# A change to a kernel

A Trainium2 kernel in Tile for eight cores. Each change is traced through the code before it is run; then its result is given, and at the end why.

## The inputs

From the reference program:

~~~python
D_MODEL = 1024
BATCH = 1
SEQ = 256
DEPTH = 1
MIX_WIDTH = D_MODEL
ATT_HEADS = 8
ATT_HEAD_DIM = 64
IDX_HEADS = 8
IDX_DIM = 64
TOPK_MAX = 256
RET_HEADS = 4
RET_QK_DIM = 128
RET_V_DIM = 128
ROPE_THETA = 10000.0
Q_BLOCK = 128
RET_CHUNK = 128
PEER_HEADS = 8
PEER_NKEYS = 128
PEER_KEY_DIM = 256
PEER_HALF = PEER_KEY_DIM // 2
PEER_TOPK = 16
N_EXPERTS = PEER_NKEYS * PEER_NKEYS
N_MOD = 6
EPS = 1e-6
IN_SPLITS = (ATT_HEADS * ATT_HEAD_DIM, ATT_HEADS * ATT_HEAD_DIM, ATT_HEADS * ATT_HEAD_DIM,
             IDX_HEADS * IDX_DIM, IDX_DIM, IDX_HEADS,
             RET_HEADS * RET_QK_DIM, RET_HEADS * RET_QK_DIM, RET_HEADS * RET_V_DIM, RET_HEADS * RET_V_DIM)
IN_COLS = (3 * ATT_HEADS * ATT_HEAD_DIM + IDX_HEADS * IDX_DIM + IDX_DIM + IDX_HEADS
           + 2 * RET_HEADS * RET_QK_DIM + 2 * RET_HEADS * RET_V_DIM)
kernel_name = "hymba_dsa_retnet_peer_adaln"
_drawn_inputs = setup_float32
def setup_float32(seed: int = 0) -> dict:
    key = jax.random.key(0)
    ks = jax.random.split(key, 13)
    f = jnp.float32
    d = D_MODEL
    nrm = jax.random.normal
    return {
        "x": nrm(ks[0], (BATCH, SEQ, d), f),
        "c": nrm(ks[1], (BATCH, d), f),
        "w_ada": nrm(ks[2], (DEPTH, d, N_MOD * d), f) * (0.5 * d ** -0.5),
        "b_ada": 0.01 * nrm(ks[3], (DEPTH, N_MOD * d), f),
        "norm_mix_g": 1.0 + 0.01 * nrm(ks[4], (DEPTH, d), f),
        "w_in": nrm(ks[5], (DEPTH, d, IN_COLS), f) * d ** -0.5,
        "w_out": nrm(ks[6], (DEPTH, MIX_WIDTH, d), f) * MIX_WIDTH ** -0.5,
        "norm_ffn_g": 1.0 + 0.01 * nrm(ks[7], (DEPTH, d), f),
        "w_pq": nrm(ks[8], (DEPTH, d, PEER_HEADS * PEER_KEY_DIM), f) * d ** -0.5,
        "sub_keys": nrm(ks[9], (DEPTH, PEER_HEADS, 2, PEER_NKEYS, PEER_HALF), f) * PEER_HALF ** -0.5,
        "u_emb": nrm(ks[10], (DEPTH, N_EXPERTS, d), f) * d ** -0.5,
        "v_emb": nrm(ks[11], (DEPTH, N_EXPERTS, d), f) * PEER_HEADS ** -0.5,
        "norm_final_g": 1.0 + 0.01 * nrm(ks[12], (d,), f),
    }
def setup_float32(seed=0):
    import zlib
    import numpy as np
    out = dict(_drawn_inputs(seed))
    spreads = {}
    factors = {'b_ada': 4.701, 'norm_mix_g': 8.0, 'norm_ffn_g': 26.604, 'norm_final_g': 33.309}
    for name, (base, spread) in spreads.items():
        noise = np.random.default_rng([zlib.crc32(name.encode()), seed]).standard_normal(out[name].shape)
        drawn = base * np.exp(spread * noise) if base else spread * noise
        out[name] = __import__('jax').numpy.asarray(drawn.astype(out[name].dtype))
    for name, factor in factors.items():
        out[name] = (out[name] * factor).astype(out[name].dtype)
    return out
def setup_inputs():
    return {k: jnp.asarray(v).astype(jnp.bfloat16) for k, v in setup_float32(0).items()}
~~~

## The kernel

This version passes the check below. Parts that the changes do not touch are left out, as marked.

~~~python
import numpy as np
import ml_dtypes
import concourse.bass as bass
import concourse.tile as tile
from concourse import mybir
from contextlib import ExitStack
DEBUG = False
DUMPS = []
F32 = mybir.dt.float32
BF = mybir.dt.bfloat16
U32 = mybir.dt.uint32
ALU = mybir.AluOpType
ACT = mybir.ActivationFunctionType
AX = mybir.AxisListType
GROUPS = [list(range(8))]
EPS = 1e-6
NEG = -3e38
C8 = ("core_a", "core_b", "hbm")
def input_shard_spec():
    return {
        "c": (None, C8),
        "w_ada": (None, C8, None),
        "w_pq": (None, None, C8),
        "sub_keys": (None, C8, None, None, None),
        "u_emb": (None, C8, None),
        "v_emb": (None, C8, None),
    }
def _tables():
    f = np.float32
    pos = np.arange(256, dtype=f)[:, None]
    inv_a = (1.0 / (f(10000.0) ** (np.arange(0, 64, 2, dtype=f) / f(64)))).astype(f)
    inv_r = (1.0 / (f(10000.0) ** np.linspace(0.0, 1.0, 64, dtype=f))).astype(f)
    aa, ar = pos * inv_a[None], pos * inv_r[None]
    def tl(m):
        return m.reshape(2, 128, -1).transpose(1, 0, 2).reshape(128, -1).astype(f)
    p = np.arange(128)
    ta = np.concatenate([tl(np.cos(aa)), tl(np.sin(aa)), tl(-np.sin(aa))], axis=1)
    tr = np.concatenate([tl(np.cos(ar)), tl(np.sin(ar)), tl(-np.sin(ar))], axis=1)
    lg = np.log(f(1.0) - f(2.0) ** (f(-5.0) - np.arange(4, dtype=f))).astype(f)
    d = (np.arange(256)[None, :] - np.arange(256)[:, None]).astype(f)
    dt = np.where(d[None] >= 0, np.exp(lg[:, None, None] * np.maximum(d, 0)[None]), 0.0)
    dt = (dt * 128.0 ** -0.5).astype(f).reshape(4 * 256, 256)
    nca = np.zeros((8, 2, 2, 16, 128), f)
    s = np.arange(256)
    for r in range(8):
        for a in range(2):
            for q in range(16):
                row = np.where(s > 128 * a + 16 * r + q, f(-1e30), -s.astype(f) * f(1e-30))
                nca[r, 0, a, q] = row[:128]
                nca[r, 1, a, q] = row[128:]
    bm = (p[:, None] // 16 == np.arange(8)[None]).astype(f)
    tb = np.concatenate([np.tile(np.arange(128), (128, 1)), bm], axis=1).astype(ml_dtypes.bfloat16)
    return ta, tr, dt, nca.reshape(512, 128), tb, np.eye(128).astype(ml_dtypes.bfloat16)
def kernel(tc, ins, outs):
    nc = tc.nc
    V, S, G, T, SY = nc.vector, nc.scalar, nc.gpsimd, nc.tensor, nc.sync
    ta_np, tr_np, dt_np, nca_np, tb_np, id_np = _tables()
    ta_d = nc.inline_tensor(ta_np, name="ta_tab")
    tr_d = nc.inline_tensor(tr_np, name="tr_tab")
    dt_d = nc.inline_tensor(dt_np, name="decay_tab")
    nca_d = nc.inline_tensor(nca_np, name="causal_tab")
    tb_d = nc.inline_tensor(tb_np, name="tb_tab")
    id_d = nc.inline_tensor(id_np, name="id_tab")
    es = ExitStack()
    pool = es.enter_context(tc.tile_pool(name="sb", bufs=1))
    wk = es.enter_context(tc.tile_pool(name="wk", bufs=2))
    pg = es.enter_context(tc.tile_pool(name="pg", bufs=8, space=bass.MemoryType.PSUM))
    share = {"act": "wada", "bd": "hhl", "AB": "wo", "gR": "un", "gsrc": "wZ", "ysrc": "xt", "yR": "wXY", "W": "wpqx",
             "oa": "h2a", "junk": "ut", "scr": "vt", "cand": "rel", "gex": "dcy", "sc2": "xo",
             "u1": "xt", "XW": "wpqx", "xT": "un", "u2": "wZ", "u3": "hhl", "u4": "wXY", "warm": "h2", "bmE": "rqz", "iotaE": "rqi"}
    def sb(shape, dtype, name):
        return pool.tile(shape, dtype, name=name, tag=share.get(name, name))
    def ps(shape, dtype=F32):
        return pg.tile(shape, dtype, name="pgt", tag="g")
    def dump(name, ap, dtype=F32):
        if not DEBUG:
            return
        h = nc.dram_tensor("dbg_" + name, list(ap.shape), dtype)
        DUMPS.append("dbg_" + name)
        SY.dma_start(out=h[:], in_=ap)
    def after(load, gate):
        tc.add_manual_dep(load.ins, gate.ins.name,
                          mybir.DependencyInfo(mybir.DependencyClass.Sync, mybir.DependencyReason.DATA), reason="gate")
    n_ex = [0]
    def exchange_n(pairs, pattern, kind, sizes=None):
        n_ex[0] += 1
        with tc.collective(replica_groups=GROUPS, shared_outs=[d for d, _ in pairs], sems=1, stream=n_ex[0]) as cc:
            (recv,) = cc.sems
            inc = 0
            for dst, src in pairs:
                inc += cc.remote_dma_broadcast_einops(dst, src, remote_sem=recv, sizes=sizes, **{kind: pattern})
            cc.wait_inc(recv, inc, acquire=[d for d, _ in pairs])
    def exchange(dst, src, pattern, kind, sizes=None):
        exchange_n([(dst, src)], pattern, kind, sizes)
    es.enter_context(tc.manual_schedule(engines={mybir.EngineType.PE, mybir.EngineType.Activation, mybir.EngineType.DVE,
                                                 mybir.EngineType.SP}))
    def bc(ap, n):
        return ap.unsqueeze(2).to_broadcast([128, ap.shape[1], n])
    x = ins["x"]
    pid = nc.sync.partition_id()
    hd = pid // 2
    par = pid % 2
    win_v = ins["w_in"][0].rearrange("(k p) n -> p k n", p=128)
    wXY = sb([128, 8, 321], BF, "wXY")
    wZ = sb([128, 8, 512], BF, "wZ")
    c_sb = sb([128, 1], BF, "c_sb")
    S.dma_start(out=c_sb[:], in_=ins["c"][0, :].rearrange("(p k) -> p k", k=1))
    wada = sb([128, 6144], BF, "wada")
    def load_ada(i, E=SY):
        return E.dma_start(out=wada[:, 1024 * i:1024 * i + 1024], in_=ins["w_ada"][0, :, 1024 * i:1024 * i + 1024])
    load_ada(0)
    load_ada(1)
    idb = sb([128, 128], BF, "idb")
    identb = idb[:]
    G.dma_start(out=identb, in_=id_d[:])
    rows = sb([72, 128], BF, "rows")
    G.dma_start(out=rows[0:48, :], in_=ins["b_ada"][0, :].rearrange("(j p) -> j p", p=128))
    for i, n in enumerate(("norm_mix_g", "norm_ffn_g")):
        G.dma_start(out=rows[48 + 8 * i:56 + 8 * i, :], in_=ins[n][0, :].rearrange("(k p) -> k p", p=128))
    G.dma_start(out=rows[64:72, :], in_=ins["norm_final_g"][:].rearrange("(k p) -> k p", p=128))
    S.dma_start(out=wXY[:, :, 0:64], in_=win_v[:, :, 2048:2112])
    nc.scalar.preload_act_table_set("natural_log_exp_and_others")
    def load_cols(w, dst, off, n):
        return SY.dma_start(out=w[:, :, dst:dst + n], in_=win_v[:, :, bass.ds(off, n)])
    load_cols(wXY, 64, 1536 + pid * 64, 64)
    xt = sb([128, 2, 1024], BF, "xt")
    for a in range(2):
        SY.dma_start(out=xt[:, a, :], in_=x[0, 128 * a:128 * a + 128, :])
    load_cols(wXY, 128, 2112 + pid, 1)
    ta = sb([128, ta_np.shape[1]], F32, "ta")
    cosA = ta[:, 0:64].rearrange("p (a f) -> p a f", a=2)
    sinA = ta[:, 64:128].rearrange("p (a f) -> p a f", a=2)
    nsinA = ta[:, 128:192].rearrange("p (a f) -> p a f", a=2)
    onesb = sb([128, 128], BF, "onesb")
    V.memset(onesb[:], 1.0)
    warm = sb([128, 512], BF, "warm")
    V.memset(warm[:], 0.0)
    c44 = sb([128, 1], F32, "c44")
    V.memset(c44[:], 44.0)
    one32 = sb([128, 1], F32, "one32")
    V.memset(one32[:], 1.0)
    def warm_up(n, rhs=None):
        rhs = warm[:] if rhs is None else rhs
        wp_ = ps([128, 512])
        for _ in range(n):
            T.matmul(wp_[:], onesb[:], rhs, start=True, stop=True)
    warm_up(9)
    ce = sb([128, 4], F32, "ce")
    V.tensor_scalar(out=ce[:, 0:1], in0=c_sb[:], scalar1=-1.0, scalar2=44.0, op0=ALU.mult, op1=ALU.min)
    S.activation(out=ce[:, 1:2], in_=ce[:, 0:1], func=ACT.Exp)
    S.activation(out=ce[:, 2:3], in_=ce[:, 1:2], func=ACT.Ln, bias=1.0)
    S.activation(out=ce[:, 3:4], in_=ce[:, 2:3], func=ACT.Exp, scale=-1.0)
    V.tensor_tensor(out=ce[:, 0:1], in0=ce[:, 3:4], in1=c_sb[:], op=ALU.mult)
    c_hl = sb([128, 2], BF, "c_hl")
    V.tensor_copy(out=c_hl[:, 0:1], in_=ce[:, 0:1])
    V.tensor_tensor(out=c_hl[:, 1:2], in0=ce[:, 0:1], in1=c_hl[:, 0:1], op=ALU.subtract)
    def mod_mm(lo, n):
        mp_ = ps([128, n, 2])
        for j in range(n):
            T.matmul(mp_[:, j, :], wada[:, 128 * (lo + j):128 * (lo + j) + 128], c_hl[:], start=True, stop=True)
        return mp_
    def mod_send(mp_, dst, n, name):
        mo = sb([128, n], F32, name)
        op = V.tensor_reduce(out=mo[:], in_=mp_[:], axis=AX.X, op=ALU.add)
        exchange(dst[:, 0:8, :], mo[:], "R p j -> S p R j", "repeat")
        return op
    mA = sb([128, 9, 16], F32, "mA")
    mB = sb([128, 9, 32], F32, "mB")
    gs = sb([128, 3, 8], F32, "gs")
    gateA = mod_send(mod_mm(0, 16), mA, 16, "moA")
    warm_up(3)
    rp = ps([128, 72], BF)
    T.transpose(rp[:], rows[:], identb[0:72, 0:72])
    V.tensor_copy(out=mA[:, 8, 0:8], in_=rp[:, 0:8])
    V.tensor_scalar(out=mA[:, 8, 8:16], in0=rp[:, 8:16], scalar1=1.0, scalar2=None, op0=ALU.add)
    V.tensor_copy(out=gs[:].rearrange("p i k -> p (i k)"), in_=rp[:, 48:72])
    V.tensor_copy(out=mB[:, 8, :], in_=rp[:, 16:48])
    V.tensor_scalar(out=mB[:, 8, 16:24], in0=rp[:, 32:40], scalar1=1.0, scalar2=None, op0=ALU.add)
    ident_t = sb([128, 128], F32, "ident_t")
    ident = ident_t[:]
    V.tensor_copy(out=ident, in_=identb)
    after(SY.dma_start(out=ta[:], in_=ta_d[:]), gateA)
    for dst, off in ((129, pid * 64), (193, 512 + pid * 64), (257, 1024 + pid * 64)):
        load_cols(wXY, dst, off, 64)
    load_cols(wZ, 0, 2120 + hd * 128, 128)
    load_cols(wZ, 128, 2632 + hd * 128, 128)
    tr = sb([128, tr_np.shape[1]], F32, "tr")
    SY.dma_start(out=tr[:], in_=tr_d[:])
    nca = sb([64, 128], F32, "nca")
    SY.dma_start(out=nca[:], in_=nca_d[bass.ds(pid * 64, 64), :])
    hhl = sb([128, 2, 8, 256], BF, "hhl")
    scr = sb([128, 5120], F32, "scr")
    ht = scr[:, 0:2048].rearrange("p (k t) -> p k t", k=8)
    def scratch(o, *dims):
        n = int(np.prod(dims))
        v_ = scr[:, o:o + n]
        if len(dims) == 1:
            return v_
        names = "abcd"[:len(dims)]
        return v_.rearrange(f"p ({' '.join(names)}) -> p {' '.join(names)}", **dict(zip(names, dims)))
    sel = sb([128, 32], F32, "sel")
    V.tensor_reduce(out=sel[:], in_=identb.rearrange("p (g t) -> p t g", g=4), axis=AX.X, op=ALU.add)
    sel2 = sb([128, 2, 64], F32, "sel2")
    V.memset(sel2[:], 0.0)
    for i in range(2):
        V.tensor_copy(out=sel2[:, i, 32 * i:32 * i + 32], in_=sel[:])
    modA = sb([128, 16], F32, "modA")
    V.tensor_reduce(out=modA[:], in_=mA[:].rearrange("p r j -> p j r"), axis=AX.X, op=ALU.add)
    A1 = sb([128, 8], F32, "A1")
    V.tensor_tensor(out=A1[:], in0=modA[:, 8:16], in1=gs[:, 0, :], op=ALU.mult)
    shl = sb([128, 2, 8], BF, "shl")
    V.tensor_copy(out=shl[:, 0, :], in_=modA[:, 0:8])
    V.tensor_tensor(out=shl[:, 1, :], in0=modA[:, 0:8], in1=shl[:, 0, :], op=ALU.subtract)
    XW = sb([128, 2, 8, 129], BF, "XW")
    ss = sb([128, 2], F32, "ss")
    rs = sb([128, 2], F32, "rs")
    junk = sb([128, 2, 1024], BF, "junk")
    xT = sb([128, 8, 256], BF, "xT")
    shw = ps([128, 129])
    def shift_rows(c0, c1):
        for k in range(8):
            for i in range(2):
                T.matmul(shw[:, c0:c1], shl[:, i, k:k + 1].to_broadcast([128, 128]), wXY[:, k, c0:c1],
                         start=k == 0 and i == 0, stop=k == 7 and i == 1)
    def xw_lo(k, E):
        E.scalar_tensor_tensor(out=XW[:, 1, k, 0:128], in0=wXY[:, k, 0:128], scalar=A1[:, k:k + 1],
                               in1=XW[:, 0, k, 0:128], op0=ALU.mult, op1=ALU.subtract)
    xTp = [ps([128, 8, 128], BF) for _ in range(2)]
    def x_transpose(a):
        for k in range(8):
            T.transpose(xTp[a][:, k, :], xt[:, a, 128 * k:128 * k + 128], identb)
    x_transpose(0)
    shift_rows(0, 128)
    x_transpose(1)
    for k in range(8):
        if k in (1, 4, 6):
            V.tensor_scalar(out=XW[:, 0, k, 0:128], in0=wXY[:, k, 0:128], scalar1=A1[:, k:k + 1], scalar2=None,
                            op0=ALU.mult)
        else:
            S.activation(out=XW[:, 0, k, 0:128], in_=wXY[:, k, 0:128], func=ACT.Identity, scale=A1[:, k:k + 1])
        xw_lo(k, V)
        if k == 3:
            V.tensor_copy(out=xT[:, :, 0:128], in_=xTp[0][:])
    for a in range(2):
        S.activation(out=junk[:, a, :], in_=xt[:, a, :], func=ACT.Square, accum_out=ss[:, a:a + 1])
    wiw = sb([128, 8], F32, "wiw")
    V.tensor_tensor(out=wiw[:], in0=wXY[:, :, 128], in1=A1[:], op=ALU.mult)
    V.tensor_copy(out=XW[:, 0, :, 128], in_=wiw[:])
    V.tensor_tensor(out=XW[:, 1, :, 128], in0=wiw[:], in1=XW[:, 0, :, 128], op=ALU.subtract)
    V.tensor_copy(out=xT[:, :, 128:256], in_=xTp[1][:])
    S.activation(out=rs[:], in_=ss[:], func=ACT.Ln, scale=1.0 / 1024, bias=EPS)
    S.activation(out=rs[:], in_=rs[:], func=ACT.Exp, scale=-0.5)
    pX = ps([128, 2, 129])
    for a in range(2):
        for n, (i, k) in enumerate([(0, k) for k in range(8)] + [(1, k) for k in (0, 1, 2, 3, 4, 5, 6, 7)]):
            T.matmul(pX[:, a, :], xT[:, k, 128 * a:128 * a + 128], XW[:, i, k, :], start=n == 0, stop=n == 15)
        if a == 0:
            shift_rows(128, 129)
    shws = scratch(3648, 129)
    S.copy(out=shws, in_=shw[:])
    pXs = scratch(4160, 2, 129)
    rX = scratch(3072, 2, 129)
    for a in range(2):
        V.scalar_tensor_tensor(out=pXs[:, a, :], in0=pX[:, a, :], scalar=rs[:, a:a + 1], in1=shws, op0=ALU.mult,
                               op1=ALU.add)
    for a in range(2):
        V.tensor_copy(out=rX[:, a, 128:129], in_=pXs[:, a, 128:129])
    dg = sb([128, 2, 128], F32, "dg")
    one_f = sb([128, 128], F32, "one_f")
    G.memset(one_f[:], 1.0)
    for a in range(2):
        G.tensor_scalar(out=dg[:, a, :], in0=ident, scalar1=rs[:, a:a + 1], scalar2=None, op0=ALU.mult)
    Rp = ps([128, 2, 128])
    for a in range(2):
        T.matmul(Rp[:, a, :], one_f[:], dg[:, a, :], start=True, stop=True)
    R = sb([128, 256], F32, "R")
    S.copy(out=R[:], in_=Rp[:].rearrange("p a t -> p (a t)"))
    def rope(E, dst, src, cos, sin, nsin, f, o):
        g = src.shape[-1] // (2 * f)
        n = 4 * g * f
        t1 = scr[:, o:o + n].rearrange("p (a c) -> p a c", a=2)
        t2 = scr[:, o + n:o + 2 * n].rearrange("p (a c) -> p a c", a=2)
        def grp(v_):
            return v_.rearrange("p a (c f) -> p a c f", f=f)
        def half(v_, h):
            w_ = v_.rearrange("p a (g h f) -> p a g h f", h=2, f=f)
            return w_[:, :, :, h, :] if g > 1 else w_[:, :, 0, h, :]
        def tab(v_):
            return v_.unsqueeze(2).to_broadcast([128, 2, g, f]) if g > 1 else v_
        E.tensor_tensor(out=grp(t1), in0=grp(src), in1=cos.unsqueeze(2).to_broadcast([128, 2, 2 * g, f]), op=ALU.mult)
        E.tensor_tensor(out=half(t2, 0), in0=half(src, 1), in1=tab(nsin), op=ALU.mult)
        E.tensor_tensor(out=half(t2, 1), in0=half(src, 0), in1=tab(sin), op=ALU.mult)
        E.tensor_tensor(out=dst, in0=t1, in1=t2, op=ALU.add)
    qiT = sb([65, 8, 2, 16], F32, "qiT")
    kiT = sb([64, 2, 128], F32, "kiT")
    rope(V, rX[:, :, 64:128], pXs[:, :, 64:128], cosA, sinA, nsinA, 32, 2048)
    def h_t(k):
        V.scalar_tensor_tensor(out=ht[:, k, :], in0=xT[:, k, :], scalar=A1[:, k:k + 1], in1=R[:], op0=ALU.mult,
                               op1=ALU.mult)
        S.activation(out=ht[:, k, :], in_=ht[:, k, :], func=ACT.Identity, bias=modA[:, k:k + 1])
        if k % 4 == 3:
            G.tensor_copy(out=hhl[:, 0, k, :], in_=ht[:, k, :])
        else:
            S.copy(out=hhl[:, 0, k, :], in_=ht[:, k, :])
    def h_lo(k, E):
        E.tensor_tensor(out=hhl[:, 1, k, :], in0=ht[:, k, :], in1=hhl[:, 0, k, :], op=ALU.subtract)
    def project(dst, w, c0, n, i, shared=False, ks=range(8)):
        for k in ks:
            for a in range(2):
                T.matmul(dst(a), hhl[:, i, k, 128 * a:128 * a + 128], w[:, k, c0:c0 + n],
                         start=k == 0 and i == 0 and (a == 0 or not shared),
                         stop=k == 7 and i == 1 and (a == 1 or not shared))
    pY = ps([128, 2, 192])
    pYa = lambda a: pY[:, a, :]
    tq = ps([128, 2, 128])
    for a in range(2):
        T.transpose(tq[0:65, a, :], rX[:, a, 64:129], ident)
    gateQ = S.copy(out=qiT[:].rearrange("q s a t -> q a s t"), in_=tq[0:65].rearrange("q a (s t) -> q a s t", s=8))
    qiR = sb([65, 8, 32], F32, "qiR")
    exchange(qiR[:], qiT[:].rearrange("q s a t -> q s (a t)"), "R q S f -> S q R f", "rearrange")
    rope(G, rX[:, :, 0:64], pXs[:, :, 0:64], cosA, sinA, nsinA, 32, 2304)
    for k in range(8):
        h_t(k)
        if k == 1:
            tk_ = ps([64, 2, 128])
            for a in range(2):
                T.transpose(tk_[:, a, :], rX[:, a, 0:64], ident)
            S.copy(out=kiT[:], in_=tk_[:])
    for k in range(8):
        h_lo(k, G)
    project(pYa, wXY, 129, 192, 0, True, range(2))
    pQ = [ps([128, 256]) for _ in range(2)]
    pQa = lambda a: pQ[a][:]
    rqz = sb([128, 2, 2, 256], F32, "rqz")
    rq = rqz[:, 0]
    rZ = rqz[:, 1]
    rqi = sb([128, 2, 2, 256], F32, "rqi")
    rqT = rqi[:, 0]
    inn = rqi[:, 1]
    cosR = tr[:, 0:128].rearrange("p (a f) -> p a f", a=2)
    sinR = tr[:, 128:256].rearrange("p (a f) -> p a f", a=2)
    nsinR = tr[:, 256:384].rearrange("p (a f) -> p a f", a=2)
    def rope1(E, a, o):
        t1 = scr[:, o:o + 256]
        t2 = scr[:, o + 256:o + 512].rearrange("p (g h f) -> p g h f", g=2, h=2)
        src = rq[:, a]
        sv = src.rearrange("p (g h f) -> p g h f", g=2, h=2)
        E.tensor_tensor(out=t1.rearrange("p (c f) -> p c f", f=64), in0=src.rearrange("p (c f) -> p c f", f=64),
                        in1=cosR[:, a, :].unsqueeze(1).to_broadcast([128, 4, 64]), op=ALU.mult)
        E.tensor_tensor(out=t2[:, :, 0, :], in0=sv[:, :, 1, :],
                        in1=nsinR[:, a, :].unsqueeze(1).to_broadcast([128, 2, 64]), op=ALU.mult)
        E.tensor_tensor(out=t2[:, :, 1, :], in0=sv[:, :, 0, :],
                        in1=sinR[:, a, :].unsqueeze(1).to_broadcast([128, 2, 64]), op=ALU.mult)
        E.tensor_tensor(out=rZ[:, a], in0=t1, in1=t2.rearrange("p g h f -> p (g h f)"), op=ALU.add)
    rel = sb([128, 2, 256], F32, "rel")
    wcol = sb([128, 2], F32, "wcol")
    wip = ps([128, 132])
    wp = wip[:, 128:130]
    for g in range(2):
        T.matmul(wp[:, g:g + 1], qiR[64:65, 4 * g:4 * g + 4, :].rearrange("q r t -> q (r t)"), one32[64:65, :],
                 start=True, stop=True)
    V.tensor_copy(out=wcol[:], in_=wp)
    selw = sb([128, 2, 128], F32, "selw")
    for g in range(2):
        V.tensor_scalar(out=selw[:, g, :], in0=sel2[:].rearrange("p h t -> p (h t)"), scalar1=wcol[:, g:g + 1],
                        scalar2=None, op0=ALU.mult)
    ip = wip[0:64, 0:128]
# ... lines 368 to 371 left out
        V.tensor_scalar(out=rel[:, g, :], in0=sp[:], scalar1=0.0, scalar2=None, op0=ALU.max)
# ... lines 373 to 376 left out
    isc = sb([64, 128], F32, "isc")
    V.tensor_tensor(out=isc[:], in0=ip, in1=nca[:], op=ALU.add)
    after(load_cols(wZ, 256, 3144 + pid * 64, 64), gateQ)
    load_cols(wZ, 320, 3144 + hd * 128 + (1 - par) * 64, 64)
    load_cols(wZ, 384, 3656 + pid * 64, 64)
    dcy = sb([128, 2, 256], F32, "dcy")
    SY.dma_start(out=dcy[:], in_=dt_d[bass.ds(hd * 256, 256), :].rearrange("(b p) i -> p b i", p=128))
    for i in range(2, 6):
        load_ada(i)
    tb = sb([128, tb_np.shape[1]], BF, "tb")
    SY.dma_start(out=tb[:], in_=tb_d[:])
    xo = sb([32, 1024], BF, "xo")
    for a in range(2):
        SY.dma_start(out=xo[16 * a:16 * a + 16, :], in_=x[0, bass.ds(pid * 16 + 128 * a, 16), :])
    wpqx = sb([128, 2, 8, 256], BF, "wpqx")
    wpq = wpqx[:, 0]
    SY.dma_start(out=wpq, in_=ins["w_pq"][0].rearrange("(k p) n -> p k n", p=128))
    sk = sb([128, 2, 128], BF, "sk")
    skT = sb([128, 2, 128], BF, "skT")
    SY.dma_start(out=sk[:], in_=ins["sub_keys"][0, 0].rearrange("h n d -> n h d"))
    wo = sb([128, 8, 1024], BF, "wo")
    wo_v = ins["w_out"][0].rearrange("(i r f) d -> i f r d", i=2, f=64)
    def load_wo(q):
        return [SY.dma_start(out=wo[64 * i:64 * i + 64, 2 * q:2 * q + 2, :], in_=wo_v[i, :, 2 * q:2 * q + 2, :])
                for i in range(2)]
    load_wo(0)
    project(pYa, wXY, 129, 192, 0, True, range(2, 8))
    project(pQa, wZ, 0, 256, 0)
    project(pYa, wXY, 129, 192, 1, True)
    rY = scratch(3392, 2, 128)
    vhl = sb([128, 2, 2, 64], BF, "vhl")
# ... lines 408 to 410 left out
    S.copy(out=pYs, in_=pY[:, :, 0:128])
    vlo = scratch(4736, 2, 64)
    S.copy(out=vlo, in_=pY[:, :, 128:192])
    S.copy(out=vhl[:, 0], in_=vlo)
# ... lines 415 to 421 left out
        S.copy(out=rq[:, a], in_=pQ[a][:])
# ... lines 423 to 428 left out
        V.max(out=m8[:, 8 * i:8 * i + 8], in_=cur[:])
# ... lines 430 to 433 left out
    V.tensor_copy(out=mo8[0:32, :], in_=m8[32:64, ::-1])
    V.tensor_copy(out=mo8[32:64, :], in_=m8[0:32, ::-1])
    thr = sb([64, 1], F32, "thr")
    V.scalar_tensor_tensor(out=mo8[:], in0=mo8[:], scalar=-5e29, in1=m8[:], op0=ALU.max, op1=ALU.max)
    V.tensor_reduce(out=thr[:], in_=mo8[:], axis=AX.X, op=ALU.min)
    msk = sb([64, 128], BF, "msk")
    gateM = V.tensor_scalar(out=msk[:], in0=isc[:], scalar1=thr[:], scalar2=1e30, op0=ALU.is_lt, op1=ALU.mult)
    mska = sb([128, 2, 2, 128], BF, "mska")
    exchange_n([(mska[:, :, h, :], msk[32 * h:32 * h + 32, :]) for h in range(2)], "R (a p) s -> S (R p) a s", "repeat",
               {"a": 2})
    u_v = ins["u_emb"][0].rearrange("(e p) d -> p e d", p=128)
    v_v = ins["v_emb"][0].rearrange("(e p) d -> p e d", p=128)
    ut = sb([128, 16, 8, 128], BF, "ut")
    uslots = []
# ... lines 448 to 452 left out
    def u_load(e):
        uus[e] = uslots[e]
        return SY.dma_start(out=uus[e], in_=u_v[:, e, :])
    def u_transpose(e):
        utp[e] = ps([128, 8, 128], BF)
        for k in range(8):
            T.transpose(utp[e][:, k, :], uus[e][:, 128 * k:128 * k + 128], identb)
    def u_evac(e, E):
        (S.copy if E is S else V.tensor_copy)(out=ut[:, e, :, :], in_=utp[e][:])
    u_load(0)
    u_load(1)
    for l_ in load_wo(1) + load_wo(2) + load_wo(3):
        after(l_, gateM)
    for e in range(2, 5):
        u_load(e)
# ... lines 468 to 473 left out
        S.copy(out=rqT[:, g, :].rearrange("p (a t) -> p a t", a=2), in_=tqs[g][:])
# ... lines 475 to 479 left out
    for b in range(2):
        T.matmul(rp_[b][:, 128 * b:256], rqT[:, 1, 128 * b:128 * b + 128], rqT[:, 0, 128 * b:256], start=True, stop=True)
    S.activation(out=qaT[:], in_=tqy[0][:], func=ACT.Copy, scale=-0.125)
    S.copy(out=kaT[:], in_=tqy[1][:])
    lp = ps([128, 384])
# ... lines 485 to 489 left out
    S.copy(out=rv[:], in_=pV[:, :, 0:128])
    S.activation(out=ge[:], in_=pV[:, :, 128:192], func=ACT.Relu, bias=c44[:])
    S.copy(out=rg[:], in_=pV[:, :, 128:192])
    S.activation(out=ge[:], in_=ge[:], func=ACT.Exp, scale=-1.0, bias=c44[:])
    S.activation(out=ge[:], in_=ge[:], func=ACT.Ln, bias=1.0)
    S.activation(out=ge[:], in_=ge[:], func=ACT.Exp, scale=-1.0)
    G.tensor_tensor(out=rg[:], in0=ge[:], in1=rg[:], op=ALU.mult)
    for b in range(2):
        V.tensor_tensor(out=inn[:, b, 128 * b:256], in0=rp_[b][:, 128 * b:256], in1=dcy[:, b, 128 * b:256], op=ALU.mult)
# ... lines 499 to 503 left out
    V.tensor_tensor(out=vhl[:, 1], in0=vlo, in1=vhl[:, 0], op=ALU.subtract)
    PT = sb([128, 3, 128], BF, "PT")
# ... lines 506 to 511 left out
    for a, (s0, s1) in enumerate(segs):
        V.tensor_tensor_reduce(out=lm[:, s0:s1], in0=lp[:, s0:s1], in1=mflat[:, a, 0:s1 - s0], scale=1.0,
                               scalar=3e38, op0=ALU.add, op1=ALU.min, accum_out=nm[:, a:a + 1])
        S.activation(out=pe[:, s0:s1], in_=lm[:, s0:s1], func=ACT.Exp, scale=-1.0, bias=nm[:, a:a + 1],
                     accum_out=den[:, a:a + 1])
    mv = sb([128, 2, 2], F32, "mv")
    sts = [wk.tile([128, 6], F32, name="bst") for _ in range(2)]
    for a in range(2):
        V.bn_stats(out=sts[a][:], in_=op_[:, a, :])
    for a in range(2):
        V.bn_aggr(out=mv[:, a, :], in_=sts[a][:])
    brs = sb([128, 2], F32, "brs")
    S.activation(out=brs[:], in_=mv[:, :, 1], func=ACT.Ln, bias=EPS)
    S.activation(out=brs[:], in_=brs[:], func=ACT.Exp, scale=-0.5)
    V.reciprocal(out=den[:], in_=den[:])
    tp = ps([128, 3, 128], BF)
    for a, (s0, s1) in enumerate(segs):
        V.tensor_scalar(out=pe[:, s0:s1], in0=pe[:, s0:s1], scalar1=den[:, a:a + 1], scalar2=None, op0=ALU.mult)
        for b in range(a + 1):
            T.transpose(tp[:, a + b, :], pe[:, s0 + 128 * b:s0 + 128 * b + 128], identb)
    S.copy(out=PT[:], in_=tp[:])
    mixr = scratch(4480, 2, 128)
    for a in range(2):
        V.scalar_tensor_tensor(out=mixr[:, a, 64:128], in0=op_[:, a, 0:64], scalar=mv[:, a, 0:1], in1=rg[:, a, :],
                               op0=ALU.subtract, op1=ALU.mult)
    mt = ps([128, 2, 128])
    for a in range(2):
        V.tensor_scalar(out=mixr[:, a, 64:128], in0=mixr[:, a, 64:128], scalar1=brs[:, a:a + 1], scalar2=None,
                        op0=ALU.mult)
# ... lines 541 to 547 left out
    def put_mix(src, p0, p1):
        o_ = mixT[p0:p1].rearrange("f s h a t -> f h a s t")
        v_ = src[p0:p1].rearrange("f a (s t) -> f a s t", s=8)
        S.copy(out=o_[:, 0], in_=v_)
        return V.tensor_tensor(out=o_[:, 1], in0=v_, in1=o_[:, 0], op=ALU.subtract)
    put_mix(mt, 64, 128)
    gateE = put_mix(av, 0, 64)
# ... lines 555 to 558 left out
    for k in range(8):
        T.transpose(tx[:, k, :], xo[:, 128 * k:128 * k + 128], identb[0:32, 0:32])
    for e in range(3):
        u_transpose(e)
    warm_up(2, wo[:, 0, 0:512])
    xoT = sb([128, 8, 32], F32, "xoT")
    S.copy(out=xoT[:], in_=tx[:])
# ... lines 566 to 569 left out
    A2 = sb([128, 8], F32, "A2")
    V.tensor_reduce(out=modB[:], in_=mB[:].rearrange("p r j -> p j r"), axis=AX.X, op=ALU.add)
    V.tensor_tensor(out=A2[:], in0=modB[:, 16:24], in1=gs[:, 1, :], op=ALU.mult)
    iotaE = sb([128, 128, 16], BF, "iotaE")
    bmE = sb([128, 8, 256], BF, "bmE")
    it_ = G.tensor_copy(out=iotaE[:], in_=tb[:, 0:128].unsqueeze(2).to_broadcast([128, 128, 16]))
    after(it_, gateE)
    bt_ = G.tensor_copy(out=bmE[:], in_=tb[:, 128:136].unsqueeze(2).to_broadcast([128, 8, 256]))
    after(bt_, gateE)
    u_evac(2, S)
    after(u_load(5), gateE)
    for e in range(6, 14):
        u_load(e)
# ... lines 583 to 596 left out
    for i in range(2):
        T.transpose(tk[:, i, :], sk[:, i, :], identb)
    u_transpose(3)
    u_transpose(4)
    sp_ = ps([128, 32])
    hs = [slice(0, 4), slice(4, 8)]
    def mx_sum(h):
        V.tensor_reduce(out=mxd[:, hs[h], :], in_=mps[h][:].rearrange("p k h t -> p k t h"), axis=AX.X, op=ALU.add)
    def mx_gate(h):
        V.tensor_tensor(out=mxd[:, hs[h], :], in0=mxd[:, hs[h], :], in1=bc(gt_m[:, hs[h]], 32), op=ALU.mult)
    def mx_add(h):
        V.tensor_tensor(out=x2[:, hs[h], :], in0=mxd[:, hs[h], :], in1=xoT[:, hs[h], :], op=ALU.add)
        S.activation(out=sq[:, hs[h], :], in_=x2[:, hs[h], :], func=ACT.Square)
        for k in range(4 * h, 4 * h + 4):
            T.matmul(sp_[:], onesb[:], sq[:, k, :], start=k == 0, stop=k == 7)
# ... lines 612 to 617 left out
    V.tensor_tensor(out=x2a[:], in0=x2[:], in1=bc(A2[:], 32), op=ALU.mult)
    r2 = sb([128, 32], F32, "r2")
    u_transpose(5)
    S.activation(out=r2[:], in_=sp_[:], func=ACT.Ln, scale=1.0 / 1024, bias=EPS)
    S.activation(out=r2[:], in_=r2[:], func=ACT.Exp, scale=-0.5)
    h2 = sb([128, 2, 8, 16], F32, "h2")
    h2o = sb([128, 2, 8, 2, 16], BF, "h2o")
# ... lines 625 to 627 left out
        V.tensor_tensor(out=h2[:, a], in0=x2a[:, :, ts_], in1=r2[:, ts_].unsqueeze(1).to_broadcast([128, 8, 16]),
                        op=ALU.mult)
    def h2_hi(a):
        V.tensor_tensor(out=h2o[:, a, :, 0, :], in0=h2[:, a], in1=bc(sh_f, 16), op=ALU.add)
    def h2_val(a):
        V.tensor_tensor(out=h2[:, a], in0=h2[:, a], in1=bc(sh_f, 16), op=ALU.add)
    def h2_lo(a):
        op = V.tensor_tensor(out=h2o[:, a, :, 1, :], in0=h2[:, a], in1=h2o[:, a, :, 0, :], op=ALU.subtract)
        exchange(h2a[:, a].rearrange("p r k h t -> p r (k h t)"), h2o[:, a].rearrange("p k h t -> p (k h t)"),
                 "R p f -> S p R f", "repeat")
        return op
    h2_hi(0)
    h2_val(0)
# ... lines 641 to 644 left out
    x2hl = sb([128, 2, 8, 32], BF, "x2hl")
    after(u_load(14), gateH)
    u_load(15)
    u_evac(3, S)
    u_evac(4, S)
    u_evac(5, V)
    for e in range(6, 14):
        u_transpose(e)
        u_evac(e, S if e in (7, 9, 12) else V)
    S.copy(out=skT[:], in_=tk[:])
    warm_up(3, wo[:, 0, 0:512])
    act = sb([128, 16, 2, 128], BF, "act")
    ups = {}
    def u_half(e):
        e2, j = e // 2, e % 2
        if j == 0:
            ups[e2] = ps([128, 2, 256])
        for k in range(8):
            T.matmul(ups[e2][:, j, :].rearrange("p (a r t) -> p a r t", a=2, r=8), ut[:, e, k, :],
                     h2a[:, :, :, k, 0, :], start=k == 0, stop=k == 7)
    def u_gelu(e2):
        S.activation(out=act[:, 2 * e2:2 * e2 + 2].rearrange("p e a t -> p e (a t)"), in_=ups[e2][:], func=ACT.Gelu)
    late = {}
    def lz(name, *args):
        if name not in late:
            late[name] = sb(*args)
        return late[name]
    qhl = sb([128, 2, 2, 2, 128], BF, "qhl")
    qps = {}
    def query(a):
        qps[a] = ps([128, 2, 128])
        for i in range(2):
            for k in range(8):
                for hl in range(2):
                    T.matmul(qps[a][:, i, :].rearrange("p (r t) -> p r t", r=8), wpq[:, k, 128 * i:128 * i + 128],
                             h2a[:, a, :, k, hl, :], start=k == 0 and hl == 0, stop=k == 7 and hl == 1)
    def query_hi(a):
        S.copy(out=qhl[:, a, 0], in_=qps[a][:])
    def query_lo(a):
        V.tensor_tensor(out=qhl[:, a, 1], in0=qps[a][:], in1=qhl[:, a, 0], op=ALU.subtract)
    def scores(a):
        scp = ps([128, 2, 128])
        for i in range(2):
            for hl in range(2):
                T.matmul(scp[:, i, :], qhl[:, a, hl, i, :], skT[:, i, :], start=hl == 0, stop=hl == 1)
        return scp
    sc2a = sb([128, 2, 2, 128], F32, "sc2")
    canda = sb([128, 2, 2, 8, 16], F32, "cand")
    gexa = sb([128, 2, 256], F32, "gex")
    def select(a, scp, mid=None):
        v16 = wk.tile([128, 2, 16], F32, name="v16")
        i16 = wk.tile([128, 2, 16], U32, name="i16")
# ... lines 697 to 703 left out
        c1 = wk.tile([128, 112], F32, name="c1")
        c2 = wk.tile([128, 112], F32, name="c2")
        t16 = wk.tile([128, 16], F32, name="t16")
        cand = canda[:, a]
        v2v = v16[:, 1, :].rearrange("p (q u) -> p u q", u=2)
        G.tensor_copy(out=cand, in_=v2v.unsqueeze(3).to_broadcast([128, 2, 8, 16]))
        cf = cand.rearrange("p u q k -> p (u q) k")
        G.tensor_tensor(out=cf, in0=cf, in1=v16[:, 0, :].unsqueeze(1).to_broadcast([128, 16, 16]), op=ALU.add)
        V.tensor_tensor(out=c1[:, 0:64].rearrange("p (a b) -> p a b", a=4),
                        in0=v16[:, 0, 0:4].unsqueeze(2).to_broadcast([128, 4, 16]),
                        in1=v16[:, 1, :].unsqueeze(1).to_broadcast([128, 4, 16]), op=ALU.add)
        V.tensor_tensor(out=c1[:, 64:112].rearrange("p (a b) -> p a b", a=12),
                        in0=v16[:, 0, 4:16].unsqueeze(2).to_broadcast([128, 12, 4]),
                        in1=v16[:, 1, 0:4].unsqueeze(1).to_broadcast([128, 12, 4]), op=ALU.add)
        nmx = wk.tile([128, 1], F32, name="nmx")
        V.tensor_scalar(out=nmx[:], in0=c1[:, 0:1], scalar1=-1.0, scalar2=None, op0=ALU.mult)
        V.max(out=t16[:, 0:8], in_=c1[:])
        V.max_index(out=i16[:, 0, 0:8], in_max=v16[:, 0, 0:8], in_values=scp[:, 0, :])
        V.match_replace(out=c2[:], in_to_replace=t16[:, 0:8], in_values=c1[:], imm_value=NEG)
        V.max_index(out=i16[:, 1, 0:8], in_max=v16[:, 1, 0:8], in_values=scp[:, 1, :])
        V.max(out=t16[:, 8:16], in_=c2[:])
        V.max_index(out=i16[:, 0, 8:16], in_max=v16[:, 0, 8:16], in_values=sc2[:, 0, :])
        V.max_index(out=i16[:, 1, 8:16], in_max=v16[:, 1, 8:16], in_values=sc2[:, 1, :])
        ib = wk.tile([128, 32], BF, name="ib")
        V.tensor_copy(out=ib[:], in_=i16[:].rearrange("p i k -> p (i k)"))
        gex = gexa[:, a]
        S.activation(out=gex, in_=cand.rearrange("p u q k -> p (u q k)"), func=ACT.Exp, bias=nmx[:])
        tex = wk.tile([128, 16], F32, name="tex")
        gz = wk.tile([128, 1], F32, name="gz")
        S.activation(out=tex[:], in_=t16[:], func=ACT.Exp, bias=nmx[:], accum_out=gz[:])
        if mid is not None:
            mid()
        V.reciprocal(out=gz[:], in_=gz[:])
        V.scalar_tensor_tensor(out=gex, in0=cand.rearrange("p u q k -> p (u q k)"), scalar=t16[:, 15:16],
                               in1=gex, op0=ALU.is_ge, op1=ALU.mult)
        gb = wk.tile([128, 256], BF, name="gb")
        V.tensor_scalar(out=gb[:], in0=gex, scalar1=gz[:], scalar2=None, op0=ALU.mult)
        return ib, gb
    ls = sb([128, 2, 2, 16], BF, "ls")
    gt = sb([128, 2, 8, 32], BF, "gt")
    def send_l(a, ib):
        tl_ = ps([32, 128], BF)
        T.transpose(tl_[:], ib[:], identb)
        li = wk.tile([32, 8, 16], BF, name="li")
        S.copy(out=li[:], in_=tl_[:].rearrange("k (s t) -> k s t", s=8))
        exchange(ls[:, a], li[:], "R (i k) S t -> S (R k) i t", "rearrange", {"i": 2})
    def send_g(a, gb):
        tg = ps([128, 2, 128], BF)
        for u in range(2):
            T.transpose(tg[:, u, :], gb[:, 128 * u:128 * u + 128], identb)
        gT = wk.tile([128, 8, 2, 16], BF, name="gT")
        g_ = S.copy(out=gT[:].rearrange("p s u t -> p u s t"), in_=tg[:].rearrange("p u (s t) -> p u s t", s=8))
        exchange(gt[:, a], gT[:].rearrange("p s u t -> p s (u t)"), "R (q k) S f -> S (R k) q f", "rearrange", {"q": 8})
        return g_
    def onehots(a):
        AB = lz("AB", [128, 2, 2, 128, 16], BF, "AB")
        bd = lz("bd", [128, 2, 8, 256], BF, "bd")
        for i in range(2):
            V.tensor_tensor(out=AB[:, a, i], in0=iotaE[:], in1=ls[:, a, i, :].unsqueeze(1).to_broadcast([128, 128, 16]),
                            op=ALU.is_equal)
        V.tensor_tensor(out=bd[:, a], in0=bmE[:],
                        in1=gt[:, a].rearrange("p q f -> p (q f)").unsqueeze(1).to_broadcast([128, 8, 256]),
                        op=ALU.mult)
    def gates(a, fill, post={}):
# ... lines 768 to 773 left out
        def first(q):
            tm = ps([128, 4, 128])
            for j in range(4):
                t = 4 * q + j
                T.matmul(tm[:, j, :], bdv[:, :, t], AB[:, a, 0, :, t], start=True, stop=True)
            tmss[q] = wk.tile([128, 4, 128], BF, name="tms")
            S.copy(out=tmss[q][:], in_=tm[:])
        first(0)
        for q in range(4):
# ... lines 783 to 787 left out
            for j in range(4):
                t = 4 * q + j
                T.matmul(gp[:, j, :], AB[:, a, 1, :, t], tmss[q][:, j, :], start=True, stop=True)
            ev = (V.tensor_copy if a or q > 1 else S.copy)(out=gv[:, 4 * q:4 * q + 4, :], in_=gp[:])
            if q in post:
                post[q]()
        exchange(gR[:, a], gsrc[:, a], "R p S f -> S p R f", "rearrange")
        return ev
    def weight(a, h):
        W = lz("W", [128, 2, 16, 128], BF, "W")
        es_ = slice(8 * h, 8 * h + 8)
        V.tensor_tensor(
            out=W[:, a, es_].rearrange("p e (r t) -> p e r t", r=8),
            in0=act[:, es_, a].rearrange("p e (r t) -> p e r t", r=8),
            in1=late["gR"][:, a].rearrange("p r (e t) -> p e r t", t=16)[:, es_], op=ALU.mult)
    def vmm(a, hf):
        W = late["W"]
        ysrc = lz("ysrc", [128, 2, 8, 8, 16], BF, "ysrc")
        step = 2 if (a, hf) == (1, 1) else 4
        for k0 in range(4 * hf, 4 * hf + 4, step):
            ya = ps([128, step, 128])
# ... lines 809 to 817 left out
    def send_y(a, k0=0, k1=8):
        yR = lz("yR", [128, 2, 8, 8, 16], BF, "yR")
        exchange(yR[:, a, :, k0:k1, :].rearrange("p r k t -> p r (k t)"),
                 late["ysrc"][:, a, :, k0:k1, :].rearrange("p s k t -> p s (k t)"), "R p S f -> S p R f", "rearrange")
    fin = {}
    def final_part(a, k0, k1):
# ... lines 824 to 826 left out
        if a not in fin:
            fin[a] = (wk.tile([128, 8, 16], F32, name="yy"), wk.tile([128, 8, 16], BF, name="sq3"), ps([128, 16]))
# ... lines 829 to 831 left out
        for i in range(2):
            T.matmul(yp[:], identb, x2hl[:, i, ks, ts_], start=i == 0, stop=False)
        for r in range(8):
            T.matmul(yp[:].rearrange("p k t -> p (k t)"), identb, yR[:, a, r, k0:k1, :].rearrange("p k t -> p (k t)"),
                     start=False, stop=r == 7)
        S.activation(out=sq3[:, ks], in_=yp[:], func=ACT.Square)
        V.tensor_tensor(out=yy[:, ks], in0=yp[:], in1=bc(gs[:, 2, ks], 16), op=ALU.mult)
    def final_sum(a, k0, k1):
        sq3, s3 = fin[a][1:]
        for k in range(k0, k1):
            T.matmul(s3[:], onesb[:], sq3[:, k, :], start=k == 0, stop=k == 7)
    def final_out(a):
        yy, sq3, s3 = fin[a]
        r3 = wk.tile([128, 16], F32, name="r3")
        S.activation(out=r3[:], in_=s3[:], func=ACT.Ln, scale=1.0 / 1024, bias=EPS)
        S.activation(out=r3[:], in_=r3[:], func=ACT.Exp, scale=-0.5)
        ob = wk.tile([128, 8, 16], BF, name="ob")
        V.tensor_tensor(out=ob[:], in0=yy[:], in1=r3[:].unsqueeze(1).to_broadcast([128, 8, 16]), op=ALU.mult)
        op2 = ps([128, 128], BF)
        T.transpose(op2[:], ob[:].rearrange("p k t -> p (k t)"), identb)
        of = wk.tile([128, 128], BF, name="of")
        V.tensor_copy(out=of[:], in_=op2[:])
        oa = lz("oaa", [128, 2, 8, 128], BF, "oa")[:, a]
        exchange(oa, of[:], "R (k t) d -> S (R t) k d", "repeat", {"k": 8})
        SY.dma_start(out=outs[0][0, 128 * a:128 * a + 128, :], in_=oa.rearrange("p k d -> p (k d)"))
    def load_v(d, gate=None):
        for q in range(4):
            l_ = SY.dma_start(out=vt[:, 4 * q:4 * q + 4, 256 * d:256 * d + 256],
                              in_=v_v[:, 4 * q:4 * q + 4, 256 * d:256 * d + 256])
            if gate is not None:
                after(l_, gate)
    vt = sb([128, 16, 1024], BF, "vt")
    load_v(0)
# ... lines 865 to 872 left out
    S.copy(out=x2hl[:, 0], in_=x2[:])
    G.tensor_tensor(out=x2hl[:, 1], in0=x2[:], in1=x2hl[:, 0], op=ALU.subtract)
# ... lines 875 to 897 left out
    def filler(e, g):
        def f():
            u_half(e)
            if g is not None:
                u_gelu(g)
        return f
    onehots(1)
    gates(0, [filler(9, 2), filler(10, 3), filler(11, 4), filler(12, 5)])
# ... lines 906 to 927 left out
~~~

## The check

Each version is built for the chip and then run in the instruction-level simulator with its race detector on. The run must end, and the outputs must be finite and agree with the reference within bounds. A version can fail by a data race, a semaphore race, a deadlock, NaN or inf, wrong values, a read of memory that it has not written, or a refusal by the build. The simulator fills memory that was never written with NaN and refuses most reads of bytes that still belong to an earlier tile. Tile gives a tile its slot at its first write; tiles of one tag take their slots in the order in which the code first writes them, while other ready work may be reordered; a deadlock over slots is found when the kernel is built. The race detector takes semaphore waits and drains, with what follows from them, as order. Queue order serves between TensorE's matmuls and transposes, except in the row-tile case below; on another engine it does not order a compute instruction's write after an earlier compute instruction's read, whatever the distance. It also counts as data races, when nothing orders them, two engines on one PSUM bank and 32-partition quadrant, reads included; two matmuls from different row tiles of one tiling mode into one bank and quadrant; and two Pool instructions in which different Q7 cores both read or both write the same 16 partitions, the cores being counted from each operand's start partition. A wait on an engine's compute instruction covers its earlier compute instructions. Most reads of SBUF or PSUM bytes last written under another tensor's name are refused, padding included.

## Change 1, to the kernel above

~~~diff
--- before.py
+++ after.py
@@ -108,25 +108,25 @@
     wada = sb([128, 6144], BF, "wada")
     def load_ada(i, E=SY):
         return E.dma_start(out=wada[:, 1024 * i:1024 * i + 1024], in_=ins["w_ada"][0, :, 1024 * i:1024 * i + 1024])
-    load_ada(0)
-    load_ada(1)
     idb = sb([128, 128], BF, "idb")
     identb = idb[:]
-    G.dma_start(out=identb, in_=id_d[:])
     rows = sb([72, 128], BF, "rows")
-    G.dma_start(out=rows[0:48, :], in_=ins["b_ada"][0, :].rearrange("(j p) -> j p", p=128))
+    xt = sb([128, 2, 1024], BF, "xt")
+    def load_cols(w, dst, off, n):
+        return SY.dma_start(out=w[:, :, dst:dst + n], in_=win_v[:, :, bass.ds(off, n)])
+    def load_x(a):
+        return SY.dma_start(out=xt[:, a, :], in_=x[0, 128 * a:128 * a + 128, :])
+    load_ada(0)
+    S.dma_start(out=identb, in_=id_d[:])
+    load_ada(1)
+    S.dma_start(out=wXY[:, :, 0:64], in_=win_v[:, :, 2048:2112])
+    SY.dma_start(out=rows[0:48, :], in_=ins["b_ada"][0, :].rearrange("(j p) -> j p", p=128))
     for i, n in enumerate(("norm_mix_g", "norm_ffn_g")):
         G.dma_start(out=rows[48 + 8 * i:56 + 8 * i, :], in_=ins[n][0, :].rearrange("(k p) -> k p", p=128))
     G.dma_start(out=rows[64:72, :], in_=ins["norm_final_g"][:].rearrange("(k p) -> k p", p=128))
-    S.dma_start(out=wXY[:, :, 0:64], in_=win_v[:, :, 2048:2112])
     nc.scalar.preload_act_table_set("natural_log_exp_and_others")
-    def load_cols(w, dst, off, n):
-        return SY.dma_start(out=w[:, :, dst:dst + n], in_=win_v[:, :, bass.ds(off, n)])
     load_cols(wXY, 64, 1536 + pid * 64, 64)
-    xt = sb([128, 2, 1024], BF, "xt")
-    for a in range(2):
-        SY.dma_start(out=xt[:, a, :], in_=x[0, 128 * a:128 * a + 128, :])
-    load_cols(wXY, 128, 2112 + pid, 1)
+    load_x(0)
     ta = sb([128, ta_np.shape[1]], F32, "ta")
     cosA = ta[:, 0:64].rearrange("p (a f) -> p a f", a=2)
     sinA = ta[:, 64:128].rearrange("p (a f) -> p a f", a=2)
@@ -164,11 +164,17 @@
         op = V.tensor_reduce(out=mo[:], in_=mp_[:], axis=AX.X, op=ALU.add)
         exchange(dst[:, 0:8, :], mo[:], "R p j -> S p R j", "repeat")
         return op
+    sel = sb([128, 32], F32, "sel")
+    V.tensor_reduce(out=sel[:], in_=identb.rearrange("p (g t) -> p t g", g=4), axis=AX.X, op=ALU.add)
+    sel2 = sb([128, 2, 64], F32, "sel2")
+    V.memset(sel2[:], 0.0)
+    for i in range(2):
+        V.tensor_copy(out=sel2[:, i, 32 * i:32 * i + 32], in_=sel[:])
     mA = sb([128, 9, 16], F32, "mA")
     mB = sb([128, 9, 32], F32, "mB")
     gs = sb([128, 3, 8], F32, "gs")
     gateA = mod_send(mod_mm(0, 16), mA, 16, "moA")
-    warm_up(3)
+    warm_up(4)
     rp = ps([128, 72], BF)
     T.transpose(rp[:], rows[:], identb[0:72, 0:72])
     V.tensor_copy(out=mA[:, 8, 0:8], in_=rp[:, 0:8])
@@ -179,7 +185,9 @@
     ident_t = sb([128, 128], F32, "ident_t")
     ident = ident_t[:]
     V.tensor_copy(out=ident, in_=identb)
-    after(SY.dma_start(out=ta[:], in_=ta_d[:]), gateA)
+    after(load_x(1), gateA)
+    load_cols(wXY, 128, 2112 + pid, 1)
+    SY.dma_start(out=ta[:], in_=ta_d[:])
     for dst, off in ((129, pid * 64), (193, 512 + pid * 64), (257, 1024 + pid * 64)):
         load_cols(wXY, dst, off, 64)
     load_cols(wZ, 0, 2120 + hd * 128, 128)
@@ -198,12 +206,6 @@
             return v_
         names = "abcd"[:len(dims)]
         return v_.rearrange(f"p ({' '.join(names)}) -> p {' '.join(names)}", **dict(zip(names, dims)))
-    sel = sb([128, 32], F32, "sel")
-    V.tensor_reduce(out=sel[:], in_=identb.rearrange("p (g t) -> p t g", g=4), axis=AX.X, op=ALU.add)
-    sel2 = sb([128, 2, 64], F32, "sel2")
-    V.memset(sel2[:], 0.0)
-    for i in range(2):
-        V.tensor_copy(out=sel2[:, i, 32 * i:32 * i + 32], in_=sel[:])
     modA = sb([128, 16], F32, "modA")
     V.tensor_reduce(out=modA[:], in_=mA[:].rearrange("p r j -> p j r"), axis=AX.X, op=ALU.add)
     A1 = sb([128, 8], F32, "A1")
@@ -233,21 +235,17 @@
     shift_rows(0, 128)
     x_transpose(1)
     for k in range(8):
-        if k in (1, 4, 6):
-            V.tensor_scalar(out=XW[:, 0, k, 0:128], in0=wXY[:, k, 0:128], scalar1=A1[:, k:k + 1], scalar2=None,
-                            op0=ALU.mult)
-        else:
-            S.activation(out=XW[:, 0, k, 0:128], in_=wXY[:, k, 0:128], func=ACT.Identity, scale=A1[:, k:k + 1])
+        S.activation(out=XW[:, 0, k, 0:128], in_=wXY[:, k, 0:128], func=ACT.Identity, scale=A1[:, k:k + 1])
         xw_lo(k, V)
-        if k == 3:
+        if k == 2:
             V.tensor_copy(out=xT[:, :, 0:128], in_=xTp[0][:])
+    G.tensor_copy(out=xT[:, :, 128:256], in_=xTp[1][:])
     for a in range(2):
         S.activation(out=junk[:, a, :], in_=xt[:, a, :], func=ACT.Square, accum_out=ss[:, a:a + 1])
     wiw = sb([128, 8], F32, "wiw")
     V.tensor_tensor(out=wiw[:], in0=wXY[:, :, 128], in1=A1[:], op=ALU.mult)
     V.tensor_copy(out=XW[:, 0, :, 128], in_=wiw[:])
     V.tensor_tensor(out=XW[:, 1, :, 128], in0=wiw[:], in1=XW[:, 0, :, 128], op=ALU.subtract)
-    V.tensor_copy(out=xT[:, :, 128:256], in_=xTp[1][:])
     S.activation(out=rs[:], in_=ss[:], func=ACT.Ln, scale=1.0 / 1024, bias=EPS)
     S.activation(out=rs[:], in_=rs[:], func=ACT.Exp, scale=-0.5)
     pX = ps([128, 2, 129])
@@ -270,6 +268,7 @@
     G.memset(one_f[:], 1.0)
     for a in range(2):
         G.tensor_scalar(out=dg[:, a, :], in0=ident, scalar1=rs[:, a:a + 1], scalar2=None, op0=ALU.mult)
+    warm_up(2)
     Rp = ps([128, 2, 128])
     for a in range(2):
         T.matmul(Rp[:, a, :], one_f[:], dg[:, a, :], start=True, stop=True)
~~~

### Trace

1. Hunks in order.
 - Hunk 1 reorders the first loads. `identb` moves from the G queue to the S queue. `rows[0:48]` moves from G to SY. The `xt` tile and `load_cols` are defined earlier, and `load_x` is new. `load_x(0)` is issued early, while the second half of `xt` and column 128 of `wXY` leave this place.
 - Hunk 2 puts `sel` and `sel2` before `mod_send`, and `warm_up(3)` becomes `warm_up(4)`.
 - Hunk 3 gates `load_x(1)` on `gateA`, followed by column 128 of `wXY` and an ungated `ta` load.
 - Hunk 4 removes the old place of `sel` and `sel2`.
 - Hunk 5 makes all eight `XW[:, 0, k, 0:128]` writes ScalarE activations, moves the first `xT` evacuation from k == 3 to k == 2, and changes the second from `V.tensor_copy` to `G.tensor_copy(out=xT[:, :, 128:256], in_=xTp[1][:])`.
 - Hunk 6 adds `warm_up(2)` before `Rp`, which takes one more PSUM tile of tag "g".

2. Hunk 1, writers and readers. Does every reader still have its bytes?
 - `identb` is written by `S.dma_start(out=identb, in_=id_d[:])`. Its readers are the `sel` reduce, the transpose of `rows`, `x_transpose` and the copy to `ident`. All come later in the code and name the same tile, so Tile draws the read-after-write wait.
 - `rows` is 72 rows: 0:48 from SY, 48:56 and 56:64 from G, 64:72 from G. 48 + 8 + 8 + 8 = 72, so `T.transpose(rp[:], rows[:], identb[0:72, 0:72])` reads only written rows.
 - `wXY` columns 0:64 come from S, 64:128 from SY, 128 from SY and 129:321 from the loop of three 64-column loads. The tile is 321 wide, so it is covered.
 - The changed queues are all DMA-capable: SP and ACT by hardware generation, neither casting. `rows` and `b_ada` are both bf16, since the inputs are cast to bfloat16, and `id_np` is bf16 like `idb`.

3. Hunk 1, tags. `xt` has tag "xt", shared later by `u1` and `ysrc`. Its first write is `load_x(0)`, still ahead of any write of those two, which belong to the expert phase. Moving the Python line that creates the tile changes no slot, because a slot is given at first write. `wXY` and `wada` remain the first tenants of their tags as well.

4. Hunk 2, `sel`. The reduce reads `identb` on VectorE before the `mod_send` reduce in the pinned VectorE order. Can VectorE block something that `identb` waits for? The `identb` DMA sits on the S queue after only the `c_sb` load and needs no VectorE result. The earlier `ce` chain goes from V to S and back to V, and the DMA precedes S's first activation. No cycle closes. `sel2` is memset and then filled with two blocks of 32 columns, i = 0 giving 0:32 and i = 1 giving 32:64, before `selw` reads it.

5. Hunk 3, the gate. `after(load_x(1), gateA)` holds SP at that load until the VectorE reduce of `mp_` finishes. That reduce needs the 16 matmuls, which need `wada` columns 0:2048. These come from `load_ada(0)` and `load_ada(1)`, both issued on SP ahead of the gated load. It also needs `c_hl`, whose input comes on the S queue. Does any instruction before `gateA` read `xt[:, 1]`? The first reader is `x_transpose(1)`, after it, followed by the `Square` for a = 1. SP is in the manual schedule, so `ta` follows the gated load in issue order even without a gate of its own; its readers are the ropes. No wait points backwards.

6. Hunk 5, the `XW` loop. For k = 0, S writes `XW[:, 0, 0, 0:128]` with the [128,1] scale `A1[:, 0:1]`, and `xw_lo(0, V)` reads it and writes `XW[:, 1, 0, 0:128]`. For k = 4, previously VectorE, S now writes and V reads across engines, with Tile's wait. For k = 7 it is the same. The operands are SBUF on both sides, and the values are the same product. `Identity` was already used for k = 0, 2, 3, 5 and 7, so no new function appears. At k == 2, VectorE reads `xTp[0]`, finished by `x_transpose(0)` long before in TensorE order.

7. Hunk 5, the second evacuation. Where does its input live, and which engine executes it?
 - The tiles are `xTp = [ps([128, 8, 128], BF) for _ in range(2)]`.
 - `ps` returns `pg.tile(shape, dtype, name="pgt", tag="g")`.
 - The pool is `pg = es.enter_context(tc.tile_pool(name="pg", bufs=8, space=bass.MemoryType.PSUM))`. So `xTp[1]` is a PSUM tile of 8 × 128 × 2 = 2048 bytes per partition, exactly one bank.
 - The engine is fixed by `V, S, G, T, SY = nc.vector, nc.scalar, nc.gpsimd, nc.tensor, nc.sync`: `G` is `nc.gpsimd`, not `nc.any`, so nothing reroutes the copy.

 The instruction is thus a GpSimd `tensor_copy` with a PSUM source. The Trainium skill's page "PSUM — Partial Sum Buffer" states that GpSimd has no PSUM port for reading or writing, and that the back end's verifier rejects any GpSimd instruction with a PSUM operand. The line has no condition around it; it stands after the k loop and is emitted once on every build.

8. Does the rest of the kernel offer a counterexample, a GpSimd read of PSUM that passes? The printed `G` operations were checked:
 - `one_f` memset, and `dg` from `ident` and `rs`: SBUF.
 - `rope(G, rX..., pXs...)`: `scratch` views, SBUF.
 - `hhl` from `ht`, and `h_lo(k, G)`: SBUF.
 - `rg` from `ge` and `rg`, `iotaE` and `bmE` from `tb`, `cand` from `v16`, `x2hl` from `x2`: SBUF.

 None reads a `ps` tile; `pX` and `Rp` are first taken out by V and S. The new line is the only printed one of its kind, so nothing printed stands against the rule.

9. Hunk 6, the added PSUM tile. First writes in code order: first warm tile 1, `mp_` 2, second warm tile 3, `rp` 4, `xTp[0]` 5, `shw` 6, `xTp[1]` 7, `pX` 8, new warm tile 9, `Rp` 10, `pY` 11 (its first write comes after `tq` and `tk_`, which shifts the numbers but not the count). With eight slots, the ninth needs one freed slot. Tile 1's last access is nine early matmuls, tile 2 is read by `gateA`, and `rp` by the V copies, all ahead in order. The new matmuls read `onesb` and `warm`, both written by memset. `warm` holds tag "h2", whose next tenant `h2` is written far later. The warm result is never read, and `start=True, stop=True` makes each write self-contained. No slot cycle follows.

10. Weighing. The load moves, the gate, the `sel` move, the all-ScalarE `XW` loop and the extra warm-up close without a fault. The one fault is `G.tensor_copy(out=xT[:, :, 128:256], in_=xTp[1][:])`: a GpSimd operand in PSUM, certain on every schedule and met while the kernel is built, before simulation. The left-out lines cannot change the engine or memory of this instruction. The forecast is a refusal by the build.

Verdict before the run: the build refuses it (chance of passing: 2 in 100).

### Result

The version was refused by the build.

~~~text
ValueError: I-279 (InstTensorCopy): ins[0], tensor 'pgt_229', is in PSUM, which the Pool engine (nc.gpsimd) cannot read or write, and the compiler refuses it. Issue this instruction on nc.vector or nc.scalar, or give it a tensor in SBUF
~~~

## Trying a fix

Step 7 found it: the message's `InstTensorCopy` on Pool, with `ins[0]` 'pgt_229' in PSUM, is `G.tensor_copy(out=xT[:, :, 128:256], in_=xTp[1][:])`. VectorE can read that bank, and its copy there keeps the ScalarE `XW` loop and the moved evacuation.

~~~diff
--- before.py
+++ after.py
@@ -240,5 +240,5 @@
         if k == 2:
             V.tensor_copy(out=xT[:, :, 0:128], in_=xTp[0][:])
-    G.tensor_copy(out=xT[:, :, 128:256], in_=xTp[1][:])
+    V.tensor_copy(out=xT[:, :, 128:256], in_=xTp[1][:])
     for a in range(2):
         S.activation(out=junk[:, a, :], in_=xt[:, a, :], func=ACT.Square, accum_out=ss[:, a:a + 1])
~~~

The copy has the same operands and now runs on an engine with a PSUM port. VectorE waits only for `x_transpose(1)`, already ahead of `pX` in TensorE order, so no cycle closes. The tile for `warm_up(2)` has no reader and its slot comes free after two matmuls. What remains is a second fault that the refusal hid, such as in the moved loads or the gate on `load_x(1)`; the trace's steps 2 to 6 and 9 speak against it. Chance of passing: 90 in 100.

The patched version passed the check.

The run confirms that moving this copy to VectorE is enough for the check; the patched version was not run on a chip. The patch cures the fault and gives up only the Pool evacuation; ScalarE would be another place. The forecast's "VectorE waits only for `x_transpose(1)`" is false: the copy stands behind `xw_lo(7, V)`, which waits for the ScalarE write of `XW[:, 0, 7, 0:128]`. No hunk was tested alone.

## Why change 1 failed

The deciding rule is that GpSimd can neither read nor write PSUM, as the Trainium skill's page "PSUM — Partial Sum Buffer" states. No schedule or timing enters; the operand alone is enough. Before the change these lines were protected by the engine: `V.tensor_copy(out=xT[:, :, 128:256], in_=xTp[1][:])` took the same PSUM tile on VectorE, which may read it.

On a chip. The build refuses this version, so no program exists and nothing reaches a chip.

The trace in hindsight. Step 7 decided it: it followed `G` to `nc.gpsimd` and `xTp` through `ps` to the PSUM pool.

One count in step 9 is false: "`pY` 11". After `Rp` as 10, the next first writes are `tq`, 11, and `tk_`, 12, so `pY`, first written by `project(pYa, wXY, 129, 192, 0, True, range(2))`, is 13. The step's own bracket admits a shift, and the finding does not rest on it.

Step 8 takes `x2`, `ge` and `rg` as SBUF although the lines that create them are left out. Step 2's list of the readers of `identb` is incomplete: `u_transpose`, the transposes of `pe` and others read it too, all later in the code, so its conclusion stands.

The patched version keeps every other line of the change. Its pass settles, for this check, the doubts on the gate, the moved `sel`, the ScalarE `XW` loop and the extra `warm_up(2)`, taken together. The trace named no second fault.

To carry over. When a change moves an evacuation copy to another engine, trace each operand back to the pool that allocated it: a copy pinned to `nc.gpsimd` may not take a PSUM tile as input or output.
